# A change to a kernel

A Trainium2 kernel in raw Bass for eight cores. Each change is traced through the code before it is run; then its result is given, and at the end why.

## The inputs

From the reference program:

~~~python
D_MODEL = 1024
BATCH = 8
SEQ = 2048
DEPTH = 1
DEC_BATCH = 128
DEC_SEQ = 1
MIX_WIDTH = 2 * D_MODEL
CONV_CH = MIX_WIDTH // 2
CONV_GROUPS = 16
SHORT_CONV_W = 3
SSM_CH = MIX_WIDTH - CONV_CH
SSM_HEAD_DIM = 64
SSM_HEADS = SSM_CH // SSM_HEAD_DIM
SSM_GROUPS = 2
SSM_STATE = 128
SSM_CONV_W = 4
SSM_CHUNK = 128
XBC_CH = SSM_CH + 2 * SSM_GROUPS * SSM_STATE
IN_COLS = 3 * CONV_CH + SSM_CH + XBC_CH + SSM_HEADS
D_FF = 4 * D_MODEL
ALPHA = (2 * DEPTH) ** 0.25
BETA = (8 * DEPTH) ** -0.25
LN_EPS = 1e-5
RMS_EPS = 1e-5
def setup_inputs(seed: int = 0) -> dict:
    key = jax.random.key(seed)
    ks = jax.random.split(key, 32)
    f32 = jnp.float32
    nrm = lambda k, shape, s: jax.random.normal(k, shape, f32) * s
    dt0 = jnp.exp(jax.random.uniform(ks[20], (DEPTH, SSM_HEADS), f32, np.log(1e-3), np.log(1e-1)))
    return {
        'x_prompt': nrm(ks[0], (BATCH, SEQ, D_MODEL), 1.0),
        'x_sample': nrm(ks[1], (DEC_BATCH, DEC_SEQ, D_MODEL), 1.0),
        'state_conv': nrm(ks[2], (DEPTH, DEC_BATCH, SHORT_CONV_W - 1, CONV_CH), 1.0),
        'state_ssm_conv': nrm(ks[3], (DEPTH, DEC_BATCH, SSM_CONV_W - 1, XBC_CH), 1.0),
        'state_ssm': nrm(ks[4], (DEPTH, DEC_BATCH, SSM_HEADS, SSM_HEAD_DIM, SSM_STATE), 0.1),
        'c_prompt': nrm(ks[5], (BATCH, D_MODEL), 1.0),
        'c_sample': nrm(ks[6], (DEC_BATCH, D_MODEL), 1.0),
        'w_ada': nrm(ks[7], (DEPTH, D_MODEL, 6 * D_MODEL), 0.1 * D_MODEL ** -0.5),
        'b_ada': nrm(ks[8], (DEPTH, 6 * D_MODEL), 0.01),
        'w_in': nrm(ks[9], (DEPTH, D_MODEL, IN_COLS), D_MODEL ** -0.5),
        'conv_w': nrm(ks[10], (DEPTH, SHORT_CONV_W, CONV_CH), SHORT_CONV_W ** -0.5),
        'conv_norm_w': 1.0 + nrm(ks[11], (DEPTH, CONV_CH), 0.02),
        'ssm_conv_w': nrm(ks[12], (DEPTH, SSM_CONV_W, XBC_CH), SSM_CONV_W ** -0.5),
        'ssm_conv_b': nrm(ks[13], (DEPTH, XBC_CH), 0.01),
        'dt_bias': dt0 + jnp.log(-jnp.expm1(-dt0)),
        'a_log': jnp.log(jax.random.uniform(ks[14], (DEPTH, SSM_HEADS), f32, 1.0, 16.0)),
        'd_skip': 1.0 + nrm(ks[15], (DEPTH, SSM_HEADS), 0.02),
        'ssm_norm_w': 1.0 + nrm(ks[16], (DEPTH, SSM_CH), 0.02),
        'w_out': nrm(ks[17], (DEPTH, MIX_WIDTH, D_MODEL), BETA * MIX_WIDTH ** -0.5),
        'ln1_g': 1.0 + nrm(ks[18], (DEPTH, D_MODEL), 0.02),
        'ln1_b': nrm(ks[19], (DEPTH, D_MODEL), 0.01),
        'w_up': nrm(ks[21], (DEPTH, D_MODEL, D_FF), D_MODEL ** -0.5),
        'w_down': nrm(ks[22], (DEPTH, D_FF, D_MODEL), BETA * D_FF ** -0.5),
        'ln2_g': 1.0 + nrm(ks[23], (DEPTH, D_MODEL), 0.02),
        'ln2_b': nrm(ks[24], (DEPTH, D_MODEL), 0.01),
    }
~~~

## The kernel

This version passes the check below. Parts that the changes do not touch are left out, as marked.

~~~python
import numpy as np
from contextlib import ExitStack
import concourse.bass as bass
import concourse.mybir as mybir
from concourse.bass_utils import run_bass_kernel_spmd
F32 = mybir.dt.float32
BF16 = mybir.dt.bfloat16
AF = mybir.ActivationFunctionType
ALU = mybir.AluOpType
AX = mybir.AxisListType
T = 2048
NS = 16
NTOK = T + NS
ALPHA = 2.0 ** 0.25
LN_EPS = 1e-5 / (ALPHA * ALPHA)
RMS_EPS = 1e-5
# ... lines 17 to 19 left out
ORDER2 = [(2048, 16), (0, 512), (512, 512), (1024, 512), (1536, 256), (1792, 256)]
V_BADA, V_CW, V_CNW, V_SCW, V_SCB = 0, 48, 72, 80, 128
V_L1G, V_L1B, V_L2G, V_L2B = 140, 148, 156, 164
# ... lines 23 to 30 stand in the diff
def mm(pe, out, pairs):
    last = None
    for i, (l, m) in enumerate(pairs):
        last = pe.matmul(out, lhsT=l, rhs=m, start=(i == 0), stop=(i == len(pairs) - 1))
    return last
def heads(ap):
    return ap.rearrange("p (h x) -> p h x", x=64)
def build_program():
# ... lines 39 to 51 left out
    cst_d = din("consts", [128, NC_])
# ... lines 53 to 61 left out
    with ExitStack() as es:
        sem = lambda n: es.enter_context(nc.semaphore(n))
        sb = lambda n, sh, dt=F32: es.enter_context(nc.sbuf_tensor("s_" + n, sh, dt))
        R1 = sb("R1", [128, 16 * NTOK], BF16)
# ... lines 66 to 68 left out
        vecs = sb("vecs", [128, NV])
        cst = sb("cst", [128, NC_])
# ... lines 71 to 74 left out
        identb = sb("identb", [128, 128], BF16)
        bonesb = sb("bonesb", [128, 128], BF16)
        onesb = sb("onesb", [128, 128], BF16)
        DI = sb("DI", [128, 8, 128], BF16)
        maskb = sb("maskb", [128, 4, 128], BF16)
# ... lines 80 to 92 left out
        xcs = sb("xcs", [128, 12, NS])
        dts = sb("dts", [128, 8, NS])
        small = sb("small", [128, 64])
        psum = es.enter_context(nc.psum_tensor("pb", [128, 4096], F32))
        psumb = psum.bitcast(BF16)
        pb = [psum[:, i * 512:(i + 1) * 512] for i in range(8)]
        pbb = [psumb[:, i * 1024:(i + 1) * 1024] for i in range(8)]
        ymix = R1[:, :].rearrange("p (k t) -> p k t", t=NTOK)
        Uv = U[:, :].rearrange("p (k t) -> p k t", t=NTOK)
        R2b = R2.bitcast(BF16)
        R1f = R1.bitcast(F32)
        Ub32 = U.bitcast(F32)
        r2f = lambda off, n: R2[:, off:off + n]
# ... lines 106 to 112 stand in the diff
            blocks.append(wblk_d[d].rearrange("p (k c) -> p k c", c=256))
            return len(blocks) - 1
        D_ADA, D_XBC, D_Z, D_CONV, D_OUT, D_MLP = 0, 24, 30, 34, 46, 54
        B_ADA = [None] * 8
        B_XBC = [addblk(D_XBC)]
        for n in range(1, 7):
            if n < 6:
                B_XBC.append(addblk(D_XBC + n))
            for _ in range(3 if n < 6 else 1):
                B_ADA.append(addblk(D_ADA + len(B_ADA)))
        B_Z = [addblk(D_Z + c) for c in range(4)]
        B_CONV = [[addblk(D_CONV + 3 * kb + g) for g in range(3)] for kb in range(4)]
        B_OUT = {}
        for cb, h in ((1, 1), (2, 0), (2, 1), (3, 0), (3, 1)):
            B_OUT[cb, h] = addblk(D_OUT + 2 * cb + h)
# ... lines 128 to 131 left out
        SEQ = [(kx, h) for h in range(2) for kx in range(4)] + [(kx, h) for kx in range(4, 12) for h in range(2)]
        LATE = [1 if n >= 5 and n % 4 else 0 for n in range(21)] + [2, 2, 0]
        d_vecs, d_cst, d_cT, d_xs, d_stc, d_stsc, d_wdt = (sem("d_" + n) for n in ("vecs", "cst", "cT", "xs", "stc", "stsc", "wdt"))
        d_w = [sem(f"d_w{i}") for i in range(NSLOT)]
        d_xin = [sem(f"d_xin{i}") for i in range(4)]
        d_ada = [sem(f"d_ada{i}") for i in range(4)]
        d_st = [sem(f"d_st{i}") for i in range(2)]
        d_bc = [sem(f"d_bc{i}") for i in range(3)]
        d_nss = [sem(f"d_nss{i}") for i in range(2)]
        d_out = sem("d_out")
        d_wo = [sem(f"d_wo{i}") for i in range(3)]
        d_x = [sem(f"d_x{i}") for i in range(7)]
        c_act, c_dve = sem("c_act"), sem("c_dve")
        mm_ada, modv, u_act, u_dve, us_ok = sem("mm_ada"), sem("modv"), sem("u_act"), sem("u_dve"), sem("us_ok")
        mm_x, mm_xs, ac0, a_tail, tap, halo, silu, xsc, cs_ok, xcs_ok, l_ns, mm_dt, dts_ok = (
            sem(n) for n in ("mm_x", "mm_xs", "ac0", "a_tail", "tap", "halo", "silu", "xsc", "cs_ok", "xcs_ok", "l_ns", "mm_dt", "dts_ok"))
# ... lines 148 to 154 stand in the diff
        p_g, p_h, p_b, p_q, a_gcs, a_cB, a_sqc, a_rsc, v_pf, v_cA, v_gb, v_ymc, v_cz, l_ncp, l_ncs = (
            sem(n) for n in ("p_g", "p_h", "p_b", "p_q", "a_gcs", "a_cB", "a_sqc", "a_rsc", "v_pf", "v_cA", "v_gb", "v_ymc", "v_cz", "l_ncp", "l_ncs"))
        mm_o, v_xs, v_dns = (sem(n) for n in ("mm_o", "v_xs", "v_dns"))
        LN = [dict((n, sem(f"{n}{j}")) for n in ("v_x", "a_lsq", "p_mean", "p_msq", "v_stat", "a_rstd", "v_ln", "l_ln", "a_ln", "v_sv")) for j in range(2)]
        mm_up, a_rl, v_h, mm_dn, v_res = sem("mm_up"), sem("a_rl"), sem("v_h"), sem("mm_dn"), sem("v_res")
        xin = [x.rearrange("p (k t) -> p k t", t=512) for x in (R1f[:, 0:4096], R1f[:, 4096:8192], r2f(12320, 4096), R1f[:, 12352:16448])]
        ustmp = xcs[:, 0:8, :]
        ada0 = r2b(0, 16384).rearrange("p (b k c) -> p b k c", k=8, c=256)
        BCT = r2b(0, 4 * T).rearrange("p (k t) -> p k t", t=T)
        xps = [psum[:, i * 1024:(i + 1) * 1024] for i in range(3)]
        xac = [r2f(4096 + i * 1024, 1024) for i in range(3)]
        cs1, cs2 = (r2f(11300 + i * 192, 192).rearrange("p (k j) -> p k j", j=NS) for i in range(2))
        seam = lambda kx, d: small[:, 16 + (kx % 2) * 12 + d * 3:16 + (kx % 2) * 12 + d * 3 + d]
        E16 = r2f(10240, 1024)[0:16, :].rearrange("p (h x) -> p h x", x=64)
        dtr = r2f(11264, 16)[0:16, :]
        grp_of = lambda c: min((c - 16) // 6, 4)
        late_ada = lambda c: pb[7][:, 320 + (c - 16 - 6 * grp_of(c)) * 17:337 + (c - 16 - 6 * grp_of(c)) * 17]
        xdt = [R1[:, i * 1024:(i + 1) * 1024] for i in range(2)]
        xTb = R1[:, 2048:3072]
# ... lines 174 to 191 stand in the diff
        DIf = DI.bitcast(F32)[:].rearrange("p k c -> p (k c)")
        maskf = maskb.bitcast(F32)[:].rearrange("p k c -> p (k c)")
        T1s, BCtok = dtf[:, 0:1024], dtf[0:16, 0:512]
# ... lines 195 to 198 left out
        sqs = kj(maskb[:].rearrange("p k c -> p (k c)")[:, 256:384])
        BCb = [stsc[:].rearrange("p a b c -> p (a b c)")[:, 0:512], nscs_sb[:].rearrange("p a b c -> p (a b c)")[:, 0:512]]
        Stb = [r2f(11040 + i * 1024, 1024).rearrange("p (k n) -> p k n", n=128) for i in range(2)]
        pful = [r2f(i * 2052, 2050) for i in range(2)]
        gcs = [r2f(4104 + i * 512, 512) for i in range(2)]
        cA = [r2f(5128 + i * 512, 512) for i in range(3)]
        cB = [r2f(6664 + i * 512, 512) for i in range(2)]
        gbcv = [r2f(7688 + i * 512, 512) for i in range(3)]
        sqb = [r2b(9224 + i * 256, 512) for i in range(3)]
        rsq = [r2f(9992 + i * 512, 512) for i in range(2)]
        ps_s = r2f(11016, 16)
# ... lines 210 to 212 left out
        wo3 = [r2b(13312 + i * 1024, 2048).rearrange("p (k c) -> p k c", c=256) for i in range(3)]
# ... lines 214 to 237 left out
        for (cb, h), b in B_OUT.items():
# ... lines 239 to 258 left out
        def load_blocks(pool, b0, b1):
            for b in range(b0, b1):
                if b >= NSLOT:
                    pool.wait_ge(*used_up[b - NSLOT])
                pool.dma_start(out=wslot(b)[:, :, :], in_=blocks[b]).then_inc(d_w[b % NSLOT], 16)
        def pe_program(pe):
            def modulation(blk0, blk1):
                for c in range(2 * blk0, 2 * blk1):
# ... lines 267 to 269 left out
                    last = mm(pe, late_ada(c), [(col(b, kk, cc), cTb[:, kk, :]) for kk in range(8)])
# ... lines 271 to 273 left out
            for n in range(8):
                if n % 2 == 0:
                    pe.wait_ge(d_ada[n // 2], 16)
                for cc in range(2):
                    c = 2 * n + cc
                    last = mm(pe, pb[5][:, c * 32:c * 32 + 17], [(ada0[:, n, kk, cc * 128:(cc + 1) * 128], cTb[:, kk, :]) for kk in range(8)])
                last.then_inc(mm_ada, 1)
            late = 8
            for n, (kx, h) in enumerate(SEQ):
# ... lines 283 to 288 left out
                for i in (2 * h, 2 * h + 1):
                    if kx == 0:
                        pe.wait_ge(u_act, 4 * (i + 1))
                        pe.wait_ge(u_dve, 4 * (i + 1))
                    last = mm(pe, xps[n % 3][:, (i % 2) * 512:(i % 2 + 1) * 512], [(col(b, kk, cc), Uv[:, kk, i * 512:(i + 1) * 512]) for kk in range(8)])
                last.then_inc(mm_x, 1)
                if n >= 8 and n % 4 == 1 or n == 23:
                    pe.wait_ge(modv, 1 + n // 4 if n < 23 else 7)
                if h == 1:
                    if kx == 0:
                        pe.wait_ge(us_ok, 2)
                    mm(pe, pb[7][:, kx * 16:(kx + 1) * 16], [(col(b, kk, cc), Uv[:, kk, T:NTOK]) for kk in range(8)]).then_inc(mm_xs, 1)
                if n == 4:
                    pe.wait_ge(d_wdt, 16)
                    for c in range(16):
                        mm(pe, pb[6][:, c * 16:(c + 1) * 16], [(Uv[:, kk, c * 128:(c + 1) * 128], wdt[:, kk, :]) for kk in range(8)])
                    mm(pe, pb[6][0:16, 256:272], [(wdt[:, kk, :], Uv[:, kk, T:NTOK]) for kk in range(8)]).then_inc(p_dt, 1)
                if n == 12:
                    pe.wait_ge(ac_dve, 1)
                    pe.wait_ge(dts_ok, 1)
                    mm(pe, pb[6][:, 0:256], [(mle, dta)]).then_inc(p_cum, 1)
                    mm(pe, pb[6][:, 256:512], [(ones, dta)]).then_inc(p_cum, 1)
                if n == 13:
# ... lines 312 to 319 stand in the diff
                    for c in range(8):
                        last = pe.transpose(out=pbb[6][0:48, c * 128:(c + 1) * 128], in_=A3[:, q * 8 + c, :], identity=identb[:])
                    last.then_inc(p_a3, 1)
                if LATE[n]:
                    modulation(late, late + LATE[n])
                    late += LATE[n]
# ... lines 326 to 353 stand in the diff
                last.then_inc(p_z, 1)
            def state(m, g):
                pe.wait_ge(l_xw, m + 1)
                if m + g >= 1:
                    pe.wait_ge(v_sadd, 2 * m + g)
                mm(pe, pb[6][:, :], [(Btok[m % 2][:, g * 128:(g + 1) * 128], xdtw[m % 2][:, g * 512:(g + 1) * 512])]).then_inc(p_st, 1)
            def out_heads(m, g):
# ... lines 361 to 367 stand in the diff
                    pe.matmul(pb[4 + g][:, cs], lhsT=DI[:, kx, :], rhs=ymix[:, 8 + kx, m * 128:(m + 1) * 128], start=True, stop=False)
                    for h2 in range(2):
                        h = 2 * kx + h2
                        hs, ps = slice(h * 64, (h + 1) * 64), slice(h2 * 64, (h2 + 1) * 64)
                        pe.matmul(pb[4 + g][ps, cs], lhsT=xdt[m % 2][:, hs], rhs=Mh[m % 2][:, h, :], start=False, stop=False)
                        last = pe.matmul(pb[4 + g][ps, cs], lhsT=Sbf[:, hs], rhs=CE[m % 2][:, h, :], start=False, stop=True)
                last.then_inc(p_y, 1)
            for c in range(18):
                m = c - 1
                if c < 16:
# ... lines 378 to 383 stand in the diff
                    if c >= 1:
                        pe.wait_ge(v_m, 4 * c)
                    for g in range(2):
                        last = pe.transpose(out=pbb[1][:, 512 + g * 128:512 + (g + 1) * 128], in_=BCT[:, g, ts_], identity=identb[:])
                    last.then_inc(p_bT, 1)
                    if c == 0:
                        pe.wait_ge(modv, 7)
                        pe.wait_ge(dts_ok, 2)
                        pe.wait_ge(xsc, 1)
# ... lines 393 to 424 stand in the diff
                        last = mm(pe, pb[7][:, k * 16:(k + 1) * 16], [(col(B_Z[k // 2], kk, k % 2), Uv[:, kk, T:NTOK]) for kk in range(8)])
                    last.then_inc(p_zs, 1)
# ... lines 427 to 439 stand in the diff
            for s in range(NI + 2):
                if s < NI:
# ... lines 442 to 448 left out
                    mm(pe, pb[s % 2][:, 0:n], [(col(B_CONV[kb][0], kk, cc), Uv[:, kk, t0:t0 + n]) for kk in range(8)]).then_inc(p_g, 1)
                    if s >= 2:
                        pe.wait_ge(v_pf, s - 1)
                    mm(pe, pb[2 + s % 2][:, 0:n], [(col(B_CONV[kb][1], kk, cc), Uv[:, kk, t0:t0 + n]) for kk in range(8)]).then_inc(p_h, 1)
                if 0 <= s - 1 < NI:
# ... lines 454 to 459 left out
                    mm(pe, pb[4 + (s - 1) % 2][:, 0:n], [(col(B_CONV[kb][2], kk, cc), Uv[:, kk, t0:t0 + n]) for kk in range(8)]).then_inc(p_b, 1)
                if 0 <= s - 2 < NI:
# ... lines 462 to 465 left out
                    mm(pe, pb[6 + s % 2][:, 0:n], [(bonesb[:], sqb[(s - 2) % 3][:, 0:n])]).then_inc(p_q, 1)
# ... lines 467 to 476 left out
            for p, (t0, n) in enumerate(ORDER1):
                for kd in range(8):
                    cb, cc = divmod(kd, 2)
# ... lines 480 to 487 left out
                    if p == 0 and kd == 3:
                        pe.wait_ge(sm_act, 7)
                        for gr in range(2):
                            last = mm(pe, pb[7][:, gr * 16:(gr + 1) * 16], [(onesb[:], sqs[:, 4 * gr + kk, :]) for kk in range(4)])
# ... lines 492 to 530 left out
        def act_program(act):
            A = lambda out, in_, func=AF.Copy, **kw: act.activation(out=out, in_=in_, func=func, **kw)
# ... lines 533 to 546 left out
            def silu_of(n):
                kx, h = SEQ[n]
                act.wait_ge(tap, 3 * n + 3)
                if h == 1:
                    act.wait_ge(halo, 6 * kx + 6)
                out = ymix[:, 8 + kx, h * 1024:(h + 1) * 1024] if kx < 8 else BCT[:, kx - 8, h * 1024:(h + 1) * 1024]
                A(out, xac[n % 3], AF.Silu, bias=vecs[:, V_SCB + kx:V_SCB + kx + 1]).then_inc(silu, 1)
            for n, (kx, h) in enumerate(SEQ):
# ... lines 555 to 557 left out
                A(xac[n % 3], xps[n % 3], AF.Copy, scale=vecs[:, V_SCW + 36 + kx:V_SCW + 37 + kx]).then_inc(ac0, 1)
                if h == 0 and kx >= 4:
                    act.wait_ge(halo, 6 * (kx - 3))
                A(small[:, (kx % 4) * 4:(kx % 4) * 4 + 3] if h == 0 else nscp_sb[:, kx, :], xps[n % 3][:, 1021:1024]).then_inc(a_tail, 1)
                if n >= 1:
                    silu_of(n - 1)
                if n == 8:
# ... lines 565 to 567 left out
                    A(spt[1], spt[1], AF.Exp, scale=-1.0).then_inc(sp_act, 1)
                    act.wait_ge(sp_act, 2)
                    A(spt[1], spt[1], AF.Ln, bias=1.0).then_inc(sp_act, 1)
                if n == 14:
                    act.wait_ge(p_cum, 2)
                    A(acs, pb[6][:, 0:256]).then_inc(ac_act, 1)
                    A(dec, pb[6][:, 256:512], AF.Exp).then_inc(ac_act, 1)
# ... lines 575 to 584 stand in the diff
            act.wait_ge(mm_dt, 1)
            A(dts[:].rearrange("p a b -> p (a b)"), pb[7][:, 192:320]).then_inc(dts_ok, 1)
            silu_of(23)
            act.wait_ge(cs_ok, 8)
            A(xcs[:], cs1, AF.Silu).then_inc(xcs_ok, 1)
            def exp_rows(c, q):
                Q = 4 * c + q
                act.wait_ge(p_row, Q + 1)
                if Q >= 2:
                    act.wait_ge(l_ce, Q - 1)
                A(Eq[q % 2], pb[2][:, :].rearrange("p (h s) -> p h s", s=128), AF.Exp).then_inc(a_E, 1)
            def exp_segs(c, q):
                Q = 4 * c + q
                act.wait_ge(p_seg, Q + 1)
                if Q >= 2:
                    act.wait_ge(v_m, Q - 1)
                A(Lq[q % 2], pb[3][:, :].rearrange("p (h s) -> p h s", s=128), AF.Exp).then_inc(a_L, 1)
            def half_tanh(k):
                act.wait_ge(p_z, k + 1)
# ... lines 604 to 613 stand in the diff
                    act.wait_ge(p_ss, m // 2)
# ... lines 615 to 660 stand in the diff
            A(t2s, t2s, AF.Exp, scale=-1.0).then_inc(sm_act, 1)
            act.wait_ge(sm_act, 2)
            A(t2s, t2s, AF.Ln, bias=1.0).then_inc(sm_act, 1)
# ... lines 664 to 670 stand in the diff
                if j >= 1:
                    act.wait_ge(v_st, 3 * j)
                for k in range(8):
                    last = A(T1s[:, k * 128:(k + 1) * 128], BCb[j % 2][:, (k // 4) * 128:(k // 4 + 1) * 128], AF.Copy, scale=xdts[:, k, j:j + 1])
                last.then_inc(a_bx, 1)
            act.wait_ge(v_cz, 2)
            for s in range(NI + 2):
# ... lines 678 to 685 left out
                if 0 <= s - 2 < NI:
# ... lines 687 to 690 left out
                    A(rsq[m % 2][:, 0:n2], pb[6 + m % 2][:, 0:n2], AF.Ln, scale=1.0 / 64, bias=RMS_EPS).then_inc(a_rsc, 1)
                    act.wait_ge(a_rsc, 2 * m + 1)
                    A(rsq[m % 2][:, 0:n2], rsq[m % 2][:, 0:n2], AF.Exp, scale=-0.5).then_inc(a_rsc, 1)
                if s < NI and i < 4:
# ... lines 695 to 697 left out
                    A(cB[s % 2], pful[k % 2][:, t0:t0 + n], AF.Identity, scale=vecs[:, V_CW + k:V_CW + k + 1]).then_inc(a_cB, 1)
# ... lines 699 to 753 left out
            def ln2_out(p, kk):
                t0, n = ORDER2[p]
                act.wait_ge(LN[1]["l_ln"], 8 * p + kk + 1)
                A(X1(kk, t0, n), lt1[(8 * p + kk) % 4][:, 0:n], AF.Identity, scale=vecs[:, V_L2G + kk:V_L2G + kk + 1],
                  bias=vecs[:, V_L2B + kk:V_L2B + kk + 1]).then_inc(LN[1]["a_ln"], 1)
# ... lines 759 to 768 left out
        def dve_program(dve):
            def tt(out, in0, in1, op):
                return dve.tensor_tensor(out=out, in0=in0, in1=in1, op=op)
            def ts(out, in0, s1, s2=None, op0=ALU.mult, op1=None):
                if op1 is None:
                    return dve.tensor_scalar(out=out, in0=in0, scalar1=s1, scalar2=None, op0=op0)
                return dve.tensor_scalar(out=out, in0=in0, scalar1=s1, scalar2=s2, op0=op0, op1=op1)
            def stt(out, in0, s, in1, op0=ALU.mult, op1=ALU.add):
                return dve.scalar_tensor_tensor(out=out, in0=in0, scalar=s, in1=in1, op0=op0, op1=op1)
            dve.wait_ge(d_cst, 16)
            dve.wait_ge(d_vecs, 16)
# ... lines 780 to 791 stand in the diff
                c0, c1 = (0, 16, 22, 28, 34, 40, 48)[grp:grp + 2]
                src = (pb[7][:, 320:320 + (c1 - c0) * 17].rearrange("p (c x) -> p c x", x=17) if grp
                       else pb[5][:, :].rearrange("p (c x) -> p c x", x=32)[:, :, 0:17])
                tt(mod[:, c0:c1, :], src, bc(vecs[:, V_BADA + c0:V_BADA + c1].unsqueeze(2), [128, c1 - c0, 17]), ALU.add).then_inc(modv, 1)
            mod_bias(0)
            dve.wait_ge(modv, 1)
            ts(mod[:, 8:16, :], mod[:, 8:16, :], 1.0, op0=ALU.add).then_inc(modv, 1)
            dve.wait_ge(modv, 2)
            for i in range(4):
                dve.wait_ge(d_xin[i], 16)
                for kk in range(1, 8, 2):
                    ts(Uv[:, kk, i * 512:(i + 1) * 512], xin[i][:, kk, :], mod[:, 8 + kk, 0:1], mod[:, kk, 0:1], ALU.mult, ALU.add).then_inc(u_dve, 1)
# ... lines 804 to 808 left out
            wb = lambda k: bc(vecs[:, V_SCW + k * 12:V_SCW + k * 12 + 12].unsqueeze(2), [128, 12, NS])
# ... lines 810 to 818 left out
            tt(cs1, cs1, bc(vecs[:, V_SCB:V_SCB + 12].unsqueeze(2), [128, 12, NS]), ALU.add).then_inc(cs_ok, 1)
            d3 = lambda ap: ap.rearrange("p (c h) -> p c h", h=16)
            for n, (kx, h) in enumerate(SEQ):
                w = lambda k: vecs[:, V_SCW + k * 12 + kx:V_SCW + k * 12 + kx + 1]
# ... lines 823 to 826 left out
                for d in (1, 2, 3):
                    if d > 1:
                        dve.wait_ge(tap, 3 * n + d - 1)
                    stt(ac[:, d:1024], ps[:, 0:1024 - d], w(3 - d), ac[:, d:1024]).then_inc(tap, 1)
                if n == 6:
                    dve.wait_ge(p_dt, 1)
                    tt(d3(spt[0]), d3(pb[6][:, 0:256]), bc(vecs[:, V_DTB:V_DTB + 16].unsqueeze(1), [128, 16, 16]), ALU.add).then_inc(sp_dve, 1)
                    dve.tensor_copy(out=dtr, in_=pb[6][0:16, 256:272]).then_inc(dts_ok, 1)
                if n == 9:
                    dve.wait_ge(sp_act, 3)
                    ts(spt[0], spt[0], 0.0, op0=ALU.max).then_inc(sp_dve, 1)
# ... lines 838 to 844 stand in the diff
                    tt(wst, acs, pb[6][:, 256:512], ALU.subtract).then_inc(ac_dve, 1)
                    r1, r2 = d3(spt[0]), d3(spt[1])
# ... lines 847 to 861 left out
            tt(cs1, cs1, cs2, ALU.add).then_inc(cs_ok, 1)
            dve.wait_ge(ac_dve, 3)
# ... lines 864 to 884 stand in the diff
                half = Sst[:, g * 512:(g + 1) * 512]
                tt(half, pb[6][:, :], half, ALU.add).then_inc(v_sadd, 1)
            def gate(m, g):
                dve.wait_ge(p_y, 2 * m + g + 1)
# ... lines 889 to 916 stand in the diff
            ts(mod[:, 40:48, :], mod[:, 40:48, :], 1.0, 1.0 / ALPHA, op0=ALU.add, op1=ALU.mult).then_inc(modv, 1)
            dve.wait_ge(modv, 10)
# ... lines 919 to 924 left out
            dve.wait_ge(v_fin, 64)
            dve.wait_ge(p_y, 32)
            dve.wait_ge(p_seg, 64)
            dve.wait_ge(l_xw, 16)
            tt(t13, dts[:], bc(vecs[:, V_DTBCH:V_DTBCH + 8].unsqueeze(2), [128, 8, NS]), ALU.add).then_inc(sm_dve, 1)
            dve.wait_ge(sm_act, 3)
            ts(t1s, t1s, 0.0, op0=ALU.max).then_inc(sm_dve, 1)
# ... lines 932 to 934 left out
            tt(dAch, dtch, bc(anegch[:, :].unsqueeze(2), [128, 8, NS]), ALU.mult).then_inc(sm_dve, 1)
            tt(xdts, xcs[:, 0:8, :], dtch, ALU.mult).then_inc(sm_dve, 1)
            def sample_state(j):
# ... lines 938 to 942 left out
                tt(T1s.rearrange("p (g k n) -> p g k n", g=2, k=4), Sj.rearrange("p (g k n) -> p g k n", g=2, k=4), bc(C.unsqueeze(2), [128, 2, 4, 128]), ALU.mult).then_inc(v_st, 1)
# ... lines 944 to 1075 left out
            for q in range(4):
# ... lines 1077 to 1088 left out
                for j, (kd, t0, n) in enumerate(dn_order(q)):
# ... lines 1090 to 1092 left out
                    if n > NS:
                        stt(X, bank_dn(q, j)[:, 0:n], mod[:, 40 + kd, 0:1], X).then_inc(v_res, 1)
# ... lines 1095 to 1114 left out
            ln_shift(LN[1], 5, ORDER2)
            dve.wait_ge(LN[1]["v_stat"], 24)
            for kk in range(8):
# ... lines 1118 to 1130 stand in the diff
            pool.wait_ge(u_act, 12)
# ... lines 1132 to 1137 stand in the diff
                    ac, tail = xac[n % 3], small[:, (kx % 4) * 4:(kx % 4) * 4 + 3]
                    pool.wait_ge(a_tail, n + 1)
                    for d in (1, 2, 3):
                        if kx >= 2:
                            pool.wait_ge(halo, 6 * (kx - 1))
                        pool.tensor_scalar(out=seam(kx, d), in0=tail[:, 3 - d:3], scalar1=vecs[:, V_SCW + (3 - d) * 12 + kx:V_SCW + (3 - d) * 12 + kx + 1],
                                           scalar2=None, op0=ALU.mult).then_inc(halo, 1)
                    pool.wait_ge(tap, 3 * n + 3)
                    for d in (1, 2, 3):
                        pool.wait_ge(halo, 6 * kx + 2 + d)
                        pool.tensor_tensor(out=ac[:, 0:d], in0=seam(kx, d), in1=ac[:, 0:d], op=ALU.add).then_inc(halo, 1)
                if n in (4, 6, 10, 14, 18, 22):
                    load_blocks(pool, nxt, nxt + (1 if n == 4 else 4))
# ... lines 1151 to 1163 stand in the diff
                    if c >= 2:
                        pool.wait_ge(p_st, 2 * (c - 1))
                    pool.tensor_tensor(out=heads(xdtw[c % 2]), in0=heads(xTb), in1=bc(wst[:, c * 16:(c + 1) * 16].unsqueeze(2), [128, 16, 64]), op=ALU.mult).then_inc(l_xw, 1)
                    for q in range(4):
                        pool.wait_ge(a_E, 4 * c + q + 1)
                        if c >= 2:
# ... lines 1170 to 1175 stand in the diff
            pool.wait_ge(d_out, 48)
            for i in range(3):
                pool.dma_start(out=wo3[i], in_=wblk_d[D_OUT + i].rearrange("p (k c) -> p k c", c=256)).then_inc(d_wo[i], 16)
            pool.wait_ge(sm_act, 4)
            for kb in range(4):
                for cc in range(2):
                    k = kb * 2 + cc
                    for j in (2 * k, 2 * k + 1):
                        pool.wait_ge(d_st[j % 2], 16 * (j // 2 + 1))
                        pool.tensor_tensor(out=Stb[j % 2], in0=Stb[j % 2], in1=bc(dAch[:, :, j].unsqueeze(2), [128, 8, 128]), op=ALU.mult).then_inc(l_sd, 1)
# ... lines 1186 to 1191 left out
                load_blocks(pool, b + 5, b + 8)
# ... lines 1193 to 1278 left out
def kernel(x_prompt, x_sample, state_conv, state_ssm_conv, state_ssm, c_prompt, c_sample,
# ... lines 1280 to 1288 left out
    vecs = np.zeros((128, NV), np.float32)
# ... lines 1290 to 1303 left out
    vecs[:, V_SNWCH:V_SNWCH + 8] = _fm(ssm_norm_w, 8)
    vecs[:, V_ALB:V_ALB + 16] = a_log[None, :]
    vecs[:, V_DTB:V_DTB + 16] = dt_bias[None, :]
    vecs[:, V_DSB:V_DSB + 16] = d_skip[None, :]
    consts = np.zeros((128, NC_), np.float32)
# ... lines 1309 to 1315 stand in the diff
    in_b, out_b = _blocks(w_in[:, 0:5632]), [_blocks(w_out[h * 1024:(h + 1) * 1024]) for h in range(2)]
    up_b, dn_b = _blocks(w_up), [_blocks(w_down[q * 1024:(q + 1) * 1024]) for q in range(4)]
    seq = [_blocks(w_ada), in_b[16:22], in_b[12:16]]
    seq += [in_b[g * 4 + kb][None] for kb in range(4) for g in (1, 2, 0)]
    seq += [out_b[h][cb][None] for cb in range(4) for h in range(2)]
# ... lines 1321 to 1356 left out
~~~

## The check

Each version is built for the chip and then run in the instruction-level simulator with its race detector on. The run must end, and the outputs must be finite and agree with the reference within bounds. A version can fail by a data race, a semaphore race, a deadlock, NaN or inf, wrong values, a read of memory that it has not written, or a refusal by the build. The simulator fills memory that was never written with NaN and refuses most reads of bytes that still belong to an earlier tile. The race detector takes semaphore waits and drains, with what follows from them, as order. Queue order serves between TensorE's matmuls and transposes, except in the row-tile case below; on another engine it does not order a compute instruction's write after an earlier compute instruction's read, whatever the distance. It also counts as data races, when nothing orders them, two engines on one PSUM bank and 32-partition quadrant, reads included; two matmuls from different row tiles of one tiling mode into one bank and quadrant; and two Pool instructions in which different Q7 cores both read or both write the same 16 partitions, the cores being counted from each operand's start partition. A wait on an engine's compute instruction covers its earlier compute instructions. Most reads of SBUF or PSUM bytes last written under another tensor's name are refused, padding included.

## Change 1, to the kernel above

~~~diff
--- before.py
+++ after.py
@@ -23,8 +23,8 @@
 V_DCH, V_ALCH, V_DTBCH, V_SNWCH = 172, 180, 188, 196
 V_ALB, V_DTB, V_DSB = 204, 220, 236
 NV = 252
-C_ID, C_MLE, C_MGT, C_BONES, C_ONES, C_SEL = 0, 128, 256, 384, 512, 640
-NC_ = 656
+C_ID, C_MLE, C_PAIR, C_BONES, C_ONES, C_SEL, C_BEHIND = 0, 128, 256, 384, 512, 640, 656
+NC_ = 784
 MASKED = -1e30
 def bc(ap, shape):
     return ap.broadcast_to(shape)
@@ -106,7 +106,6 @@
         r2b = lambda off, n: R2b[:, 2 * off:2 * off + n]
         ident = cst[:, C_ID:C_ID + 128]
         mle = cst[:, C_MLE:C_MLE + 128]
-        mgt = cst[:, C_MGT:C_MGT + 128]
         ones = cst[:, C_ONES:C_ONES + 128]
         blocks = []
         def addblk(d):
@@ -148,7 +147,7 @@
         p_dt, sp_dve, sp_act, p_cum, ac_act, ac_dve, v_a3, p_a3, a_a3 = (
             sem(n) for n in ("p_dt", "sp_dve", "sp_act", "p_cum", "ac_act", "ac_dve", "v_a3", "p_a3", "a_a3"))
         p_xT, p_bT, p_cb, p_row, p_seg, p_y, p_st, p_z, p_ss = (sem(n) for n in ("p_xT", "p_bT", "p_cb", "p_row", "p_seg", "p_y", "p_st", "p_z", "p_ss"))
-        a_xt, a_btok, a_E, a_L, a_sbf, a_th, a_sq, a_rs = (sem(n) for n in ("a_xt", "a_btok", "a_E", "a_L", "a_sbf", "a_th", "a_sq", "a_rs"))
+        v_cb, a_xt, a_btok, a_E, a_L, l_sbf, a_th, a_sq, a_rs = (sem(n) for n in ("v_cb", "a_xt", "a_btok", "a_E", "a_L", "l_sbf", "a_th", "a_sq", "a_rs"))
         v_xd, v_m, v_sadd, v_z, v_gate, v_fin, v_s0 = (sem(n) for n in ("v_xd", "v_m", "v_sadd", "v_z", "v_gate", "v_fin", "v_s0"))
         l_xw, l_ce, l_dec = sem("l_xw"), sem("l_ce"), sem("l_dec")
         sm_dve, sm_act, p_sT, a_bx, l_sd, v_st, p_zs, zs_ok, p_sn = (sem(n) for n in ("sm_dve", "sm_act", "p_sT", "a_bx", "l_sd", "v_st", "p_zs", "zs_ok", "p_sn"))
@@ -174,18 +173,17 @@
         xdtw = [R1[:, 3072 + i * 1024:4096 + i * 1024] for i in range(2)]
         Btok = [R1[:, 5120 + i * 256:5376 + i * 256] for i in range(2)]
         A3 = R1[:, 5632:6400].rearrange("p (c x) -> p c x", x=48)
-        acs3 = R1[0:48, 6400:8448]
+        acs3 = R1[:, 6400:8448]
         sqp = R1[:, 8448:10496].rearrange("p (k t) -> p k t", t=256)
         Lq = [R1f[:, 5248 + i * 512:5760 + i * 512].rearrange("p (h s) -> p h s", s=128) for i in range(2)]
         Eq = [R1f[:, 6272 + i * 512:6784 + i * 512].rearrange("p (h s) -> p h s", s=128) for i in range(2)]
         th = R1f[:, 7296:7808].rearrange("p (k t) -> p k t", t=256)
         zs = [r2f(4096 + i * 2048, 2048).rearrange("p (k t) -> p k t", t=256) for i in range(2)]
         sel = r2b(8192, 2048)[0:48, :].rearrange("p (h s) -> p h s", s=128)
-        nsel = r2b(9216, 2048)[0:48, :].rearrange("p (h s) -> p h s", s=128)
+        nsel = r2b(9216, 2048).rearrange("p (h s) -> p h s", s=128)
         Mh = [r2b(10240 + i * 1024, 2048).rearrange("p (h s) -> p h s", s=128) for i in range(2)]
         CE = [r2b(12288 + i * 1024, 2048).rearrange("p (h s) -> p h s", s=128) for i in range(2)]
         Sst, Sbf = r2f(14336, 1024), r2b(15360, 1024)
-        rstdp = r2f(15872, 512).rearrange("p (g t) -> p g t", t=256)
         dtall, dta, acs, dec, wst = (dtb[:, i, :] for i in range(5))
         spt = [r2f(7168 + i * 256, 256) for i in range(2)]
         dtf = dtb[:].rearrange("p a b -> p (a b)")
@@ -312,8 +310,8 @@
                     for k in range(8):
                         last = pe.matmul(pb[7][:, 192 + k * 16:208 + k * 16], lhsT=E16[:, 2 * k:2 * k + 2, :], rhs=dtr, start=True, stop=True)
                     last.then_inc(mm_dt, 1)
-                if n in (19, 21):
-                    q = (n - 19) // 2
+                if n in (18, 21):
+                    q = (n - 18) // 3
                     pe.wait_ge(v_a3, 5)
                     if q == 1:
                         pe.wait_ge(a_a3, 1)
@@ -326,28 +324,25 @@
             pe.wait_ge(ac_dve, 3)
             pe.wait_ge(silu, 23)
             pe.wait_ge(a_tail, 23)
-            pe.wait_ge(v_s0, 4)
+            pe.wait_ge(v_s0, 9)
             def rows(c, q):
                 if 4 * c + q >= 1:
                     pe.wait_ge(a_E, 4 * c + q)
                 for j in range(4):
-                    last = pe.matmul(pb[2][:, j * 128:(j + 1) * 128], lhsT=sel[:, 4 * q + j, :], rhs=acs3[:, c * 128:(c + 1) * 128], start=True, stop=True)
+                    last = pe.matmul(pb[2][:, j * 128:(j + 1) * 128], lhsT=sel[:, 4 * q + j, :], rhs=acs3[0:48, c * 128:(c + 1) * 128], start=True, stop=True)
                 last.then_inc(p_row, 1)
             def segs(c, q):
                 if 4 * c + q >= 1:
                     pe.wait_ge(a_L, 4 * c + q)
-                pe.matmul(pb[3][:, :], lhsT=identb[:], rhs=maskb[:], start=True, stop=False)
-                pe.matmul(pb[3][:, :], lhsT=acs3[:, c * 128:(c + 1) * 128], rhs=nsel[:, 4 * q:4 * q + 4, :], start=False, stop=False)
+                pe.matmul(pb[3][:, :], lhsT=acs3[:, c * 128:(c + 1) * 128], rhs=nsel[:, 4 * q:4 * q + 4, :], start=True, stop=False)
                 for j in range(4):
-                    last = pe.matmul(pb[3][:, j * 128:(j + 1) * 128], lhsT=sel[:, 4 * q + j, :], rhs=acs3[:, c * 128:(c + 1) * 128], start=False, stop=(j == 3))
+                    last = pe.matmul(pb[3][:, j * 128:(j + 1) * 128], lhsT=sel[:, 4 * q + j, :], rhs=acs3[0:48, c * 128:(c + 1) * 128], start=False, stop=(j == 3))
                 last.then_inc(p_seg, 1)
             def gate_proj(c, u):
                 k = 2 * c + u
                 ku = (c % 2) * 2 + u
                 if k >= 1:
                     pe.wait_ge(v_z, k)
-                if u == 1 and c >= 3 and c % 2 == 1:
-                    pe.wait_ge(a_rs, c - 2)
                 pe.wait_ge(*loaded(B_Z[ku]))
                 for cc in range(2):
                     last = mm(pe, pb[7][:, cc * 256:(cc + 1) * 256], [(col(B_Z[ku], kk, cc), Uv[:, kk, (c // 2) * 256:(c // 2 + 1) * 256]) for kk in range(8)])
@@ -361,7 +356,7 @@
                 pe.wait_ge(v_m, 4 * m + 2 * g + 2)
                 pe.wait_ge(l_ce, 4 * m + 2 * g + 2)
                 if m >= 1:
-                    pe.wait_ge(a_sbf, 2 * (m - 1) + g + 1)
+                    pe.wait_ge(l_sbf, 2 * (m - 1) + g + 1)
                     pe.wait_ge(v_gate, 2 * (m - 1) + g + 1)
                 for kx in range(4 * g, 4 * g + 4):
                     cs = slice((kx % 4) * 128, (kx % 4 + 1) * 128)
@@ -378,6 +373,8 @@
                     ts_ = slice(c * 128, (c + 1) * 128)
                     if c >= 1:
                         pe.wait_ge(v_xd, c)
+                    if c >= 4 and c % 2 == 0:
+                        pe.wait_ge(v_fin, 4 * (c - 2))
                     for kx in range(8):
                         last = pe.transpose(out=pbb[0][:, kx * 128:(kx + 1) * 128], in_=ymix[:, 8 + kx, ts_], identity=identb[:])
                     last.then_inc(p_xT, 1)
@@ -393,32 +390,31 @@
                         pe.wait_ge(a_a3, 2)
                     if c == 7:
                         pe.wait_ge(silu, 24)
-                    gate_proj(c, 0)
+                    rows(c, 0)
+                    segs(c, 0)
                     pe.wait_ge(a_btok, c + 1)
                     for g in range(2):
                         last = pe.matmul(pb[1][:, g * 128:(g + 1) * 128], lhsT=BCT[:, g, ts_], rhs=BCT[:, 2 + g, ts_], start=True, stop=True)
                     last.then_inc(p_cb, 1)
-                    rows(c, 0)
-                    segs(c, 0)
+                    rows(c, 1)
+                    segs(c, 1)
+                    gate_proj(c, 0)
                 if 1 <= c <= 16:
                     state(m, 0)
-                if c < 16:
-                    rows(c, 1)
-                    segs(c, 1)
-                if 1 <= c <= 16:
                     out_heads(m, 0)
-                if c >= 3 and c % 2 == 1:
-                    pe.wait_ge(v_z, min(2 * c + 1, 32))
-                    pe.wait_ge(a_sq, 2 * (c - 1))
-                    if c == 17:
-                        pe.wait_ge(zs_ok, 1)
-                    for g in range(2):
-                        last = mm(pe, pb[7][:, g * 256:(g + 1) * 256], [(onesb[:], sqp[:, 4 * g + kk, :]) for kk in range(4)])
-                    last.then_inc(p_ss, 1)
                 if c < 16:
                     rows(c, 2)
                     segs(c, 2)
+                if c >= 3 and c % 2 == 1:
+                    pe.wait_ge(v_xd, min(c + 1, 16))
+                    pe.wait_ge(a_sq, 2 * (c - 1))
+                    for g in range(2):
+                        last = mm(pe, pb[0][:, g * 256:(g + 1) * 256], [(onesb[:], sqp[:, 4 * g + kk, :]) for kk in range(4)])
+                    last.then_inc(p_ss, 1)
+                if c < 16:
                     gate_proj(c, 1)
+                    rows(c, 3)
+                    segs(c, 3)
                 if c == 16:
                     pe.wait_ge(v_z, 32)
                     for k in range(8):
@@ -427,13 +423,10 @@
                 if 1 <= c <= 16:
                     state(m, 1)
                     out_heads(m, 1)
-                if c < 16:
-                    rows(c, 3)
-                    segs(c, 3)
             pe.wait_ge(xcs_ok, 1)
-            pe.wait_ge(v_xd, 16)
+            pe.wait_ge(a_L, 64)
             for k in range(4):
-                last = pe.transpose(out=pb[0][0:16, k * 128:(k + 1) * 128], in_=xcs[:, 8 + k, :], identity=ident)
+                last = pe.transpose(out=pb[3][0:16, k * 128:(k + 1) * 128], in_=xcs[:, 8 + k, :], identity=ident)
             last.then_inc(p_sT, 1)
             pe.wait_ge(sm_act, 5)
             pe.wait_ge(v_fin, 64)
@@ -575,10 +568,11 @@
                 if n == 17:
                     act.wait_ge(ac_dve, 2)
                     A(wst, wst, AF.Exp, scale=-1.0).then_inc(ac_act, 1)
-                if n in (21, 23):
-                    q = (n - 21) // 2
+                if n in (19, 22):
+                    q = (n - 19) // 3
                     act.wait_ge(p_a3, q + 1)
-                    A(acs3[:, q * 1024:(q + 1) * 1024], pbb[6][0:48, 0:1024]).then_inc(a_a3, 1)
+                    act.wait_ge(v_s0, 9)
+                    A(acs3[0:48, q * 1024:(q + 1) * 1024], pbb[6][0:48, 0:1024]).then_inc(a_a3, 1)
             act.wait_ge(mm_xs, 12)
             act.wait_ge(modv, 7)
             A(nscs_sb[:, :, :, 2], pb[7][:, 0:192].rearrange("p (k j) -> p k j", j=NS)).then_inc(xsc, 1)
@@ -604,10 +598,6 @@
                 if k >= 1:
                     act.wait_ge(v_z, k)
                 A(th, pb[7][:, :].rearrange("p (k t) -> p k t", t=256), AF.Tanh, scale=0.5).then_inc(a_th, 1)
-            def cast_state(m, g):
-                act.wait_ge(v_sadd, 2 * m + g + 1)
-                act.wait_ge(p_y, 2 * m + g + 1)
-                A(Sbf[:, g * 512:(g + 1) * 512], Sst[:, g * 512:(g + 1) * 512]).then_inc(a_sbf, 1)
             def square(m, g):
                 act.wait_ge(v_gate, 2 * m + g + 1)
                 if m >= 2 and m % 2 == 0:
@@ -615,46 +605,41 @@
                 ts_ = slice((m % 2) * 128, (m % 2 + 1) * 128)
                 A(sqp[:, 4 * g:4 * g + 4, ts_], zs[(m // 2) % 2][:, 4 * g:4 * g + 4, ts_], AF.Square).then_inc(a_sq, 1)
             for c in range(18):
-                m = c - 1
                 if c < 16:
                     act.wait_ge(p_xT, c + 1)
                     if c >= 1:
                         act.wait_ge(l_xw, c)
                     A(xTb, pbb[0][:, 0:1024]).then_inc(a_xt, 1)
+                    exp_rows(c, 0)
+                    exp_segs(c, 0)
                     act.wait_ge(p_bT, c + 1)
                     if c >= 2:
                         act.wait_ge(p_st, 2 * (c - 1))
                     A(Btok[c % 2], pbb[1][:, 512:768]).then_inc(a_btok, 1)
                 if c >= 2:
                     square(c - 2, 0)
+                if c < 16:
+                    exp_rows(c, 1)
+                    exp_segs(c, 1)
+                if c >= 2:
                     square(c - 2, 1)
                 if c < 16:
                     half_tanh(2 * c)
-                    exp_rows(c, 0)
-                    exp_segs(c, 0)
-                    exp_rows(c, 1)
-                    exp_segs(c, 1)
-                if 1 <= c <= 16:
-                    cast_state(m, 0)
+                    exp_rows(c, 2)
+                    exp_segs(c, 2)
                 if c == 16:
                     act.wait_ge(p_zs, 1)
                     A(zsS[:].rearrange("p k j -> p (k j)"), pb[7][:, 0:128]).then_inc(zs_ok, 1)
                 if c >= 3 and c % 2 == 1:
                     P = (c - 3) // 2
                     act.wait_ge(p_ss, P + 1)
-                    if P >= 1:
-                        act.wait_ge(v_fin, 8 * P)
-                    A(rstdp, pb[7][:, :].rearrange("p (g t) -> p g t", t=256), AF.Ln, scale=1.0 / 512, bias=4 * RMS_EPS).then_inc(a_rs, 1)
+                    A(pb[0][:, :], pb[0][:, :], AF.Ln, scale=1.0 / 512, bias=4 * RMS_EPS).then_inc(a_rs, 1)
                     act.wait_ge(a_rs, 2 * P + 1)
-                    A(rstdp, rstdp, AF.Exp, scale=-0.5).then_inc(a_rs, 1)
+                    A(pb[0][:, :], pb[0][:, :], AF.Exp, scale=-0.5).then_inc(a_rs, 1)
                 if c < 16:
-                    exp_rows(c, 2)
-                    exp_segs(c, 2)
-                    half_tanh(2 * c + 1)
                     exp_rows(c, 3)
                     exp_segs(c, 3)
-                if 1 <= c <= 16:
-                    cast_state(m, 1)
+                    half_tanh(2 * c + 1)
             act.wait_ge(sm_dve, 1)
             A(t2s, t1s, AF.Abs).then_inc(sm_act, 1)
             act.wait_ge(sm_act, 1)
@@ -664,7 +649,7 @@
             act.wait_ge(sm_dve, 4)
             A(dAch, dAch, AF.Exp).then_inc(sm_act, 1)
             act.wait_ge(p_sT, 1)
-            A(BCtok, pb[0][0:16, :]).then_inc(sm_act, 1)
+            A(BCtok, pb[3][0:16, :]).then_inc(sm_act, 1)
             def sample_bx(j):
                 act.wait_ge(d_bc[1 + j % 2], 16 * (j // 2 + 1))
                 act.wait_ge(sm_dve, 5)
@@ -780,12 +765,14 @@
             for kx in range(8):
                 last = ts(DI[:, kx, :], ident, vecs[:, V_DCH + kx:V_DCH + kx + 1])
             last.then_inc(c_dve, 1)
-            ts(maskb[:], bc(cst[:, C_MGT:C_MGT + 128].unsqueeze(1), [128, 4, 128]), MASKED).then_inc(c_dve, 1)
             dve.wait_ge(c_act, 6)
             ts(aneg[:], aneg[:], -1.0).then_inc(c_dve, 1)
             ts(anegch[:], anegch[:], -1.0).then_inc(c_dve, 1)
+            dve.memset(nsel[32:64], 0.0).then_inc(v_s0, 1)
+            ts(nsel[64:128], bc(cst[64:128, C_BEHIND:C_BEHIND + 128].unsqueeze(1), [64, 16, 128]), MASKED).then_inc(v_s0, 1)
+            dve.wait_ge(v_s0, 2)
             for out, sign in ((sel, 1.0), (nsel, -1.0)):
-                ts(out, bc(cst[0:48, C_SEL:C_SEL + 16].unsqueeze(2), [48, 16, 128]), sign).then_inc(v_s0, 1)
+                ts(out[0:48], bc(cst[0:48, C_SEL:C_SEL + 16].unsqueeze(2), [48, 16, 128]), sign).then_inc(v_s0, 1)
             ts(E16, bc(cst[0:16, C_ID:C_ID + 16].unsqueeze(2), [16, 16, 64]), 1.0).then_inc(c_dve, 1)
             def mod_bias(grp):
                 dve.wait_ge(mm_ada, (8, 11, 14, 17, 20, 24)[grp])
@@ -838,7 +825,7 @@
                     dve.wait_ge(sp_dve, 2)
                     tt(dtall, spt[0], spt[1], ALU.add).then_inc(sp_dve, 1)
                     dve.wait_ge(sp_dve, 3)
-                    dve.wait_ge(c_dve, 5)
+                    dve.wait_ge(c_dve, 4)
                     tt(d3(dta), d3(dtall), bc(aneg[:, :].unsqueeze(1), [128, 16, 16]), ALU.mult).then_inc(ac_dve, 1)
                 if n == 15:
                     dve.wait_ge(ac_act, 2)
@@ -864,21 +851,25 @@
             def finish(P, kx0):
                 dve.wait_ge(a_rs, 2 * P + 2)
                 for kx in range(kx0, kx0 + 4):
-                    stt(ymix[:, 8 + kx, P * 256:(P + 1) * 256], zs[P % 2][:, kx, :], vecs[:, V_SNWCH + kx:V_SNWCH + kx + 1], rstdp[:, kx // 4, :],
+                    stt(ymix[:, 8 + kx, P * 256:(P + 1) * 256], zs[P % 2][:, kx, :], vecs[:, V_SNWCH + kx:V_SNWCH + kx + 1], pb[0][:, (kx // 4) * 256:(kx // 4 + 1) * 256],
                         ALU.mult, ALU.mult).then_inc(v_fin, 1)
             def gate_silu(c, u):
                 k = 2 * c + u
                 ku = (c % 2) * 2 + u
                 dve.wait_ge(a_th, k + 1)
                 if c >= 4:
-                    dve.wait_ge(v_fin, 8 * ((c - 4) // 2) + 4 * (c % 2) + 4)
+                    dve.wait_ge(v_fin, 8 * ((c - 4) // 2) + 8)
                 stt(zs[(c // 2) % 2][:, 2 * ku:2 * ku + 2, :], th, 1.0, pb[7][:, :].rearrange("p (k t) -> p k t", t=256), ALU.add, ALU.mult).then_inc(v_z, 1)
+            def mask_scores(c):
+                dve.wait_ge(p_cb, c + 1)
+                cb = pb[1][:, 0:256].rearrange("p (g t) -> p g t", t=128)
+                tt(cb, cb, bc(mle.unsqueeze(1), [128, 2, 128]), ALU.mult).then_inc(v_cb, 1)
             def weigh(c, q):
                 dve.wait_ge(a_L, 4 * c + q + 1)
-                dve.wait_ge(p_cb, c + 1)
+                dve.wait_ge(v_cb, c + 1)
                 if c >= 2:
                     dve.wait_ge(p_y, 2 * (c - 2) + q // 2 + 1)
-                tt(Mh[c % 2][:, 4 * q:4 * q + 4, :], Lq[q % 2], bc(pb[1][:, (q // 2) * 128:(q // 2 + 1) * 128].unsqueeze(1), [128, 4, 128]), ALU.mult).then_inc(v_m, 1)
+                stt(Mh[c % 2][:, 4 * q:4 * q + 4, :], Lq[q % 2], 1.0, bc(pb[1][:, (q // 2) * 128:(q // 2 + 1) * 128].unsqueeze(1), [128, 4, 128]), ALU.min, ALU.mult).then_inc(v_m, 1)
             def add_state(m, g):
                 dve.wait_ge(p_st, 2 * m + g + 1)
                 dve.wait_ge(l_dec, m + 1)
@@ -889,28 +880,32 @@
                 dve.wait_ge(v_z, 4 * (m // 2) + 2 * g + 2)
                 Z = zs[(m // 2) % 2][:, 4 * g:4 * g + 4, (m % 2) * 128:(m % 2 + 1) * 128]
                 tt(Z, pb[4 + g][:, :].rearrange("p (k s) -> p k s", s=128), Z, ALU.mult).then_inc(v_gate, 1)
-            for c in range(20):
+            for c in range(18):
                 m = c - 1
-                if c >= 4:
-                    finish((c - 4) // 2, 4 * (c % 2))
                 if c < 16:
                     dve.wait_ge(a_xt, c + 1)
                     if c >= 2:
                         dve.wait_ge(p_y, 2 * (c - 1))
                     tt(heads(xdt[c % 2]), heads(pbb[0][:, 0:1024]), bc(dtall[:, c * 16:(c + 1) * 16].unsqueeze(2), [128, 16, 64]), ALU.mult).then_inc(v_xd, 1)
-                    gate_silu(c, 0)
+                    mask_scores(c)
                     weigh(c, 0)
                     weigh(c, 1)
+                    gate_silu(c, 0)
                 if 1 <= c <= 16:
                     add_state(m, 0)
                     gate(m, 0)
                 if c < 16:
-                    gate_silu(c, 1)
                     weigh(c, 2)
                     weigh(c, 3)
+                if c >= 3 and c % 2 == 1:
+                    finish((c - 3) // 2, 0)
+                if c < 16:
+                    gate_silu(c, 1)
                 if 1 <= c <= 16:
                     add_state(m, 1)
                     gate(m, 1)
+                if c >= 3 and c % 2 == 1:
+                    finish((c - 3) // 2, 4)
             dve.wait_ge(modv, 7)
             ts(mod[:, 32:40, :], mod[:, 32:40, :], 1.0, op0=ALU.add).then_inc(modv, 1)
             ts(mod[:, 16:24, :], mod[:, 16:24, :], 1.0, 1.0 / ALPHA, op0=ALU.add, op1=ALU.mult).then_inc(modv, 1)
@@ -1118,13 +1113,13 @@
                 ln_scale(LN[1], 5, kk, ORDER2, freed2)
         def pool_program(pool):
             for i in range(4):
+                if i == 3:
+                    load_blocks(pool, B_XBC[0], B_XBC[0] + 1)
                 pool.dma_start(out=r2b(2048 * i, 4096), in_=wada_d[i]).then_inc(d_ada[i], 16)
             pool.dma_start(out=wdt[:], in_=wdt_d.rearrange("p (k c) -> p k c", c=16)).then_inc(d_wdt, 16)
-            pool.wait_ge(mm_ada, 8)
-            load_blocks(pool, B_XBC[0], B_XBC[0] + 1)
-            pool.wait_ge(d_xin[1], 16)
+            pool.wait_ge(d_xin[0], 16)
             load_blocks(pool, B_XBC[1], B_XBC[1] + 1)
-            pool.wait_ge(d_xin[3], 16)
+            pool.wait_ge(d_xin[2], 16)
             load_blocks(pool, B_XBC[1] + 1, B_XBC[2])
             pool.wait_ge(d_stsc, 16)
             pool.tensor_copy(out=nscs_sb[:, :, :, 0:2], in_=stsc[:, :, :, 1:3]).then_inc(l_ns, 1)
@@ -1132,6 +1127,12 @@
             pool.wait_ge(u_dve, 12)
             pool.memset(Sst, 0.0).then_inc(v_s0, 1)
             pool.memset(Sbf, 0.0).then_inc(v_s0, 1)
+            pool.wait_ge(v_s0, 6)
+            pool.memset(acs3[32:64, :], 0.0).then_inc(v_s0, 1)
+            for i in range(2):
+                pool.wait_ge(v_s0, 7 + i)
+                pool.tensor_copy(out=acs3[64:128, i * 1024:(i + 1) * 1024].rearrange("p (c s) -> p c s", s=128), in_=bc(cst[64:128, C_PAIR:C_PAIR + 128].unsqueeze(1), [64, 8, 128])).then_inc(v_s0, 1)
+            pool.wait_ge(v_s0, 9)
             nxt = B_XBC[2]
             for n, (kx, h) in enumerate(SEQ):
                 if h == 1:
@@ -1151,13 +1152,17 @@
                     nxt += 1 if n == 4 else 4
             assert nxt == B_Z[3] + 1
             nxt = B_Z[3] + 1
-            pool.wait_ge(v_s0, 4)
+            def cast_state(m, g):
+                pool.wait_ge(v_sadd, 2 * m + g + 1)
+                pool.wait_ge(p_y, 2 * m + g + 1)
+                pool.tensor_copy(out=Sbf[:, g * 512:(g + 1) * 512], in_=Sst[:, g * 512:(g + 1) * 512]).then_inc(l_sbf, 1)
+            pool.wait_ge(v_s0, 9)
             pool.wait_ge(ac_dve, 3)
             for c in range(17):
                 m = c - 1
                 if c >= 1:
                     if m >= 1:
-                        pool.wait_ge(a_sbf, 2 * m)
+                        pool.wait_ge(l_sbf, 2 * m)
                     pool.tensor_tensor(out=heads(Sst), in0=heads(Sst), in1=bc(dec[:, m * 16:(m + 1) * 16].unsqueeze(2), [128, 16, 64]), op=ALU.mult).then_inc(l_dec, 1)
                 if c < 16:
                     pool.wait_ge(a_xt, c + 1)
@@ -1170,6 +1175,11 @@
                             pool.wait_ge(p_y, 2 * (c - 2) + q // 2 + 1)
                         pool.tensor_tensor(out=CE[c % 2][:, 4 * q:4 * q + 4, :], in0=Eq[q % 2],
                                            in1=bc(BCT[:, 2 + q // 2, c * 128:(c + 1) * 128].unsqueeze(1), [128, 4, 128]), op=ALU.mult).then_inc(l_ce, 1)
+                        if c >= 1 and q >= 2:
+                            cast_state(m, q - 2)
+                if c == 16:
+                    cast_state(m, 0)
+                    cast_state(m, 1)
             load_blocks(pool, nxt, B_CONV[0][2] + 1)
             load_blocks(pool, B_CONV[0][2] + 1, B_CONV[1][1] + 1)
             pool.wait_ge(v_fin, 64)
@@ -1309,7 +1319,8 @@
     idx = np.arange(128)
     consts[:, C_ID:C_ID + 128] = np.eye(128, dtype=np.float32)
     consts[:, C_MLE:C_MLE + 128] = (idx[:, None] <= idx[None, :])
-    consts[:, C_MGT:C_MGT + 128] = (idx[:, None] > idx[None, :])
+    consts[64:, C_PAIR:C_PAIR + 128] = (idx[:64, None] == idx[None, :] // 2)
+    consts[64:, C_BEHIND:C_BEHIND + 128] = (idx[:64, None] > idx[None, :] // 2)
     consts[:, C_BONES:C_BONES + 128] = ((idx[:, None] // 64) == (idx[None, :] // 64))
     consts[:, C_ONES:C_ONES + 128] = 1.0
     consts[0:48, C_SEL:C_SEL + 16] = np.tile(np.eye(16, dtype=np.float32), (3, 1))
~~~

### Trace

1. The hunks in order.
 - Constants: `C_PAIR` replaces `C_MGT` and `C_BEHIND` is added at 656; `NC_` is 784.
 - `mgt` goes.
 - Semaphores: `v_cb` is new, and `a_sbf` becomes `l_sbf`.
 - Views: `acs3` and `nsel` take 128 partitions; `rstdp` goes.
 - PE setup: A3 transposes at n = 18, 21; `v_s0` waits go from 4 to 9; the mask matmul folds into K = 128.
 - PE chunk loop: reordered; `p_ss` moves to bank 0; the B/C transposes move to bank 3.
 - ACT: copies at n = 19, 22; `cast_state` goes; rstd is computed in place in bank 0.
 - DVE: `nsel` is built in three pieces; `c_dve` wait 5 becomes 4; `mask_scores` is added; `finish` reads bank 0.
 - Pool: early loads move; `acs3[32:128]` is filled; `cast_state` arrives, reading `Sst` and writing `Sbf`.
 - Host: new constant planes.

2. Mask arithmetic. Row 64+p of `acs3` is 1 where p = s//2; row 64+p of `nsel` is -1e30 where p > t//2. The product is -1e30 exactly where s//2 > t//2, so only s = t+1 with t even escapes. There the exponent is a single positive step dt·|A|, about 40 at the largest from the given input scales, so Exp stays finite. `ALU.min` with 1.0 caps it, and `mask_scores` multiplies by `mle`, zero for s > t. Partitions 48:64 are zero in both operands: `nsel[32:64]` is memset before `nsel[0:48]`, and `acs3[32:64]` before ACT's `acs3[0:48]`. Values hold.

3. `v_s0` counts. DVE: memset 1, masked piece 2, `wait_ge(v_s0, 2)`, `sel` 3, `nsel` 4. Pool: `Sst` 5, `Sbf` 6, then `acs3` 7, 8, 9. Could a Pool increment meet DVE's wait for 2? Pool's first follows `pool.wait_ge(u_dve, 12)`, and `u_dve` rises only after DVE passed that wait. Pool's wait for 6 needs all six; waits 7 and 8 need its own last increments. ACT waits for 9 before writing `acs3[0:48]`. `acs3` is R1f 3200:4224, under xin[0] and xin[1], both consumed by `u_act`/`u_dve` 12. Closed.

4. `c_dve`: DI 1, aneg 2, anegch 3, E16 4. The old maskb increment is gone, so 4 agrees with the old 5. Other `c_dve` waits, if any, are in left-out lines. The A3 producer for `pe.wait_ge(v_a3, 5)` at n = 18 is also partly left out (847 to 861), as is the slot layout behind the earlier `load_blocks`. None of these is used.

5. Bank 0. At odd c PE waits `v_xd` ≥ min(c+1, 16) before the sums, so both the ACT and DVE reads of xT are done (xdt waits `a_xt`). ACT then runs Ln, waits `a_rs` 2P+1, and runs Exp; `finish` waits 2P+2. At c = 3, P = 0 gives `v_fin` 8; PE at c = 4 waits 4·(4-2) = 8 before overwriting. At c = 15, P = 6 gives 56. At c = 17 PE waits `a_sq` 32, which needs `v_gate` 32 from DVE at c = 16, after `finish(6, 4)`. Closed. DVE operands take one PSUM input each, as the Trainium skill's PSUM page requires.

6. Bank 1. ACT's Btok read precedes the scores by `a_btok` c+1; `mask_scores` waits `p_cb`, `weigh` waits `v_cb` c+1, and PE's next transposes wait `v_m` 4c. No two engines share the bank unordered. Bank 7: `gate_proj` keeps `v_z`; the `zsS` read is later covered by `sm_act` 5, since that ACT instruction follows it. Bank 3: PE waits `a_L` 64 before the B/C transposes, and `sm_act` 5 before going on. `BCtok` lands on `dtall`; its last reader, xdt(15), is covered by the `v_xd` 16 wait at c = 17.

7. Is there a deadlock in the new order? At c = 5, m = 4: Pool does CE q = 2, then `cast_state(4, 0)` needs `v_sadd` 9 and `p_y` 9. DVE's `add_state(4, 0)` precedes weigh 2; PE's `out_heads(4, 0)` precedes rows 2. CE q = 3 then needs `a_E` 24, and `exp_rows(5, 3)` needs `l_ce` 22, which is q = 1. `segs(5, 3)` follows `gate_proj(5, 1)`, needing `v_z` 11 from `gate_silu(5, 0)`, earlier on DVE. The sums at c = 5 need `a_sq` 8, from `square(3, 1)`, before exp 2 on ACT. `cast_state(4, 1)` needs `v_sadd` 10 and `p_y` 10, after `segs(5, 3)`. At c = 16 Pool does the two casts with no CE. No cycle appears.

8. Moved casts: who waits for them? `cast_state` issues `pool.tensor_copy(out=Sbf[...], in_=Sst[...]).then_inc(l_sbf, 1)`. Pool's own rescale waits `l_sbf` 2m, at most 30 (c = 16, m = 15). PE's `out_heads(15, g)` waits 2·14+g+1, so 29 and 30. Casts (15, 0) and (15, 1) make increments 31 and 32. No printed wait reaches either, and since `l_sbf` is a new name, an unchanged line cannot wait on it.

9. What next touches those bytes? `Sst` is R2 14336:15360 and `Sbf` is 15360:15872. `wo3[i]` is `r2b(13312 + i * 1024, 2048)`: i = 1 covers 14336:15360 and i = 2 covers 15360:16384. Pool issues these DMAs just after
 `load_blocks(...)`, `pool.wait_ge(v_fin, 64)`, `pool.wait_ge(d_out, 48)`.
 So wo3[1] overwrites all of `Sst`, which the last casts read, and wo3[2] overwrites all of `Sbf`, which they write.

10. Does another wait cover the casts? `v_fin` 64 comes from `finish(7, 4)` on DVE, which rests on `a_rs` 16 and `gate(15, 1)`. Those lead back to PE's `p_y` 32, which needs `l_sbf` only to 30. In the old code ACT did the casts at c = 16 before the Ln and Exp at c = 17, so `a_rs` 16 and hence `v_fin` 64 covered them; moving them to Pool removed that chain. `d_out` 48 counts output DMAs whose issuing lines are left out, but they cannot wait on `l_sbf`. Pool's other semaphores in the chunk loop, `l_dec`, `l_xw` and `l_ce`, all finish before the last casts, and `l_sd` comes after the wo3 DMAs. The `used_up` waits in `load_blocks` are for earlier slot users; no instruction there waits on a Pool compute result after the casts.

11. Does Pool's queue order help? The Trainium skill's GPSIMD page says completion gates what waits on the instruction's semaphore and does not hold back the next Pool instruction. A DMA moves its bytes on the DMA engines. The check states that the race detector takes semaphore waits and drains, with what follows from them, as order, and that outside TensorE queue order does not order a compute instruction's write after an earlier compute instruction's read. The rescale of `Sst` does wait on `l_sbf` for the same hazard, yet the wo3 DMAs do not. The DMA writes are therefore unordered with the final casts: a write after a read on `Sst` and a write after a write on `Sbf`.

12. Ranking: the mask, semaphore counts, banks and instruction order close where the lines are printed. The unordered pair of casts (15, 0), (15, 1) against wo3[1] and wo3[2] does not depend on timing, since no semaphore path joins them. The forecast is a data race in SBUF, reported when the wo3 weights are loaded over `Sst` and `Sbf`. The left-out A3 lines and slot layout leave some doubt about an earlier failure.

Verdict before the run: it fails with a data race (chance of passing: 14 in 100).

### Result

The version failed with a data race.

~~~text
RaceCondition: Single-core race (core 0)
WRITE(s_R2) without proper synchronization with prior op READ(s_R2) which is Pool instruction #240, but this WRITE is only synchronized with Pool instructions through #239. The current op is SDMA packets on SWDGE queue 0 (qPoolDynamic) engines 0,1,2,3,4,5,6,7,8,9,10,11,12,13,14,15 (#37 on engine 0).
Prior Instruction I-15103 :  PL TensorCopy out=[dt.bfloat16@s_R2_set+30720:[[33024, 128], [1, 512]]] in=[dt.float32@s_R2_set+14336:[[16512, 128], [1, 512]]]  update:S[l_sbf]++1
Current Instruction I-15120 :  PL DMACopy out=[dt.bfloat16@s_R2_set+28672:[[33024, 128], [1, 2048]]] in=[dt.float32@wblk_set+12320768:[[2048, 128], [1, 2048]]] queue=qPoolDynamic mode=Copy oob_is_err=True cce_op=AluOpType.bypass single_packet=False ant_dge_precooked=False  update:S[d_wo1]+=16
~~~

## Trying a fix

Steps 8 to 10 found it: Pool #240 (I-15103) is cast (15, 0), reading Sst from 14336; I-15120 is the wo3[1] load, writing bf16 offset 28672, the same bytes. Ordering stops at #239. Both wo3 loads need l_sbf 32, covering cast (15, 1) also.

~~~diff
--- before.py
+++ after.py
@@ -1185,4 +1185,5 @@
             pool.wait_ge(v_fin, 64)
             pool.wait_ge(d_out, 48)
+            pool.wait_ge(l_sbf, 32)
             for i in range(3):
                 pool.dma_start(out=wo3[i], in_=wblk_d[D_OUT + i].rearrange("p (k c) -> p k c", c=256)).then_inc(d_wo[i], 16)
~~~

Sixteen chunks with two casts each raise l_sbf to exactly 32, so the wait is met, and both final casts precede it in Pool's program. Their inputs do not depend on the wo3 loads, so no cycle arises. The wait orders the loads after the reads of Sst and the writes of Sbf. The remaining risk is a later fault, in the sample stage or in left-out lines, that this race hid. Chance of passing: 88 in 100.

The patched version passed the check.

The run confirms that the race is gone and that none hidden behind it shows in the simulator; the patched version was not run on a chip. The wait cures the fault by ordering the last casts before the loads. It gives up the overlap of these casts with `wo3[0]`, which ends at 14336, below `Sst`. The wait could stand after that load instead, before `wo3[1]`. No part of the change is undone.

## Why change 1 failed

The rule comes from the check: it takes semaphore waits and drains, with what follows from them, as order, so Pool's queue order does not order a DMA's write after an earlier Pool compute instruction's read. Before the change, ACT did the casts at c = 16, ahead of its rstd Exp at c = 17, so `a_rs` 16 and then `v_fin` 64 covered them.

On a chip (not run) the reported pair could spoil only a dead value, since `out_heads` ends at m = 15 and uses cast 14. The unreported write of `Sbf` against `wo3[2]` could spoil weights; the GPSIMD page grants no completion order between Pool instructions, and whether the DMA would overtake was not tried.

The trace in hindsight. The forecast of the trace was right. Steps 8 to 10 decided it. Step 2's "about 40" is an estimate that `ALU.min` and `mle` make harmless only while Exp stays finite. Step 4 left the A3 producer and slot layout open, and step 10's words on `used_up` rest partly on left-out lines, though the new name `l_sbf` closes that path. The patched version passes with the mask, early loads and A3 timing unchanged, which settles those doubts for the simulator. The `Sbf` write pair follows from the code and was not reported; the same wait orders it.

To carry over. When an operation moves to another engine, find which waits covered its last instances through the old engine, and compare the new semaphore's final count with the highest wait before its buffers are reused, including by a DMA issued from the same queue. Where that wait falls short, the last instances, if they are compute instructions off TensorE, are safe only if another wait or an explicit drain before the reuse covers them.
